# A change to a kernel

A Trainium2 kernel in Tile. Each change is traced through the code before it is run; then its result is given, and at the end why.

## The inputs

From the reference program:

~~~python
D_MODEL = 1024
BATCH = 1
SEQ = 512
DEPTH = 2
A_HEADS = 4
A_HEAD_DIM = 64
A_WIDTH = A_HEADS * 2 * A_HEAD_DIM
Q_BLOCK = 128
B_WIDTH = 512
B_GROUPS = 4
B_GROUP_DIM = B_WIDTH // B_GROUPS
B_CHUNK = 128
C_HEADS = 8
C_HEAD_DIM = 64
C_WIDTH = C_HEADS * C_HEAD_DIM
C_PATTERNS = ((128, 1), (512, 4), (2048, 16))
C_BLOCK = 128
N_BRANCH = 3
BRANCH_WIDTH = 512
IN_COLS = 4 * A_WIDTH + 3 * B_WIDTH + 4 * C_WIDTH + N_BRANCH * D_MODEL
ROPE_THETA = 500000.0
ROPE_FRAC = 4
EPS = 1e-6
kernel_name = 'hybrid_diffattn_sgu_dilated_gated_merge'
_drawn_inputs = setup_inputs
def setup_inputs(seed: int = 0) -> dict:
    key = jax.random.key(seed)
    ks = jax.random.split(key, 16)
    f32 = jnp.float32
    x = jax.random.normal(ks[0], (BATCH, SEQ, D_MODEL), f32)
    positions = jnp.broadcast_to(jnp.arange(SEQ, dtype=jnp.int32)[None, :], (BATCH, SEQ))
    norm_g = 1.0 + 0.05 * jax.random.normal(ks[1], (DEPTH, D_MODEL), f32)
    w_in = jax.random.normal(ks[2], (DEPTH, D_MODEL, IN_COLS), f32) * D_MODEL ** -0.5
    lam_q1 = 0.1 * jax.random.normal(ks[3], (DEPTH, A_HEAD_DIM), f32)
    lam_k1 = 0.1 * jax.random.normal(ks[4], (DEPTH, A_HEAD_DIM), f32)
    lam_q2 = 0.1 * jax.random.normal(ks[5], (DEPTH, A_HEAD_DIM), f32)
    lam_k2 = 0.1 * jax.random.normal(ks[6], (DEPTH, A_HEAD_DIM), f32)
    subln_g = 1.0 + 0.05 * jax.random.normal(ks[7], (DEPTH, 2 * A_HEAD_DIM), f32)
    sgu_ln_g = 1.0 + 0.05 * jax.random.normal(ks[8], (DEPTH, B_WIDTH), f32)
    sgu_ln_b = 0.02 * jax.random.normal(ks[9], (DEPTH, B_WIDTH), f32)
    sgu_w = jax.random.normal(ks[10], (DEPTH, B_GROUPS, B_CHUNK, B_CHUNK), f32) * B_CHUNK ** -0.5
    sgu_b = 1.0 + 0.1 * jax.random.normal(ks[11], (DEPTH, B_GROUPS, B_CHUNK), f32)
    w_branch = jax.random.normal(ks[12], (DEPTH, N_BRANCH, BRANCH_WIDTH, D_MODEL), f32) * BRANCH_WIDTH ** -0.5
    w_out = jax.random.normal(ks[13], (DEPTH, D_MODEL, D_MODEL), f32) * (2.0 * D_MODEL) ** -0.5
    final_g = 1.0 + 0.05 * jax.random.normal(ks[14], (D_MODEL,), f32)
    return {'x': x, 'positions': positions, 'norm_g': norm_g, 'w_in': w_in,
            'lam_q1': lam_q1, 'lam_k1': lam_k1, 'lam_q2': lam_q2, 'lam_k2': lam_k2,
            'subln_g': subln_g, 'sgu_ln_g': sgu_ln_g, 'sgu_ln_b': sgu_ln_b,
            'sgu_w': sgu_w, 'sgu_b': sgu_b, 'w_branch': w_branch, 'w_out': w_out,
            'final_g': final_g}
def setup_inputs(seed=0):
    import zlib
    import numpy as np
    out = dict(_drawn_inputs(seed))
    spreads = {}
    factors = {'lam_q1': 2.984,
     'lam_k1': 3.338,
     'lam_q2': 3.522,
     'subln_g': 4.694,
     'sgu_ln_g': 8.0,
     'sgu_ln_b': 28.677,
     'sgu_b': 2.706}
    for name, (base, spread) in spreads.items():
        noise = np.random.default_rng([zlib.crc32(name.encode()), seed]).standard_normal(out[name].shape)
        drawn = base * np.exp(spread * noise) if base else spread * noise
        out[name] = __import__('jax').numpy.asarray(drawn.astype(out[name].dtype))
    for name, factor in factors.items():
        out[name] = (out[name] * factor).astype(out[name].dtype)
    return out
~~~

## The kernel

This version passes the check below. Parts that the changes do not touch are left out, as marked.

~~~python
import math
from functools import partial
from contextlib import ExitStack, contextmanager
import concourse.bass as bass
import concourse.tile as tile
from concourse import mybir
from concourse._compat import with_exitstack
from concourse.masks import make_identity
F32 = mybir.dt.float32
F32R = mybir.dt.float32r
BF16 = mybir.dt.bfloat16
I32 = mybir.dt.int32
AF = mybir.ActivationFunctionType
ALU = mybir.AluOpType
AX = mybir.AxisListType
PSUM = bass.MemoryType.PSUM
P = 128
D = 1024
S = 512
DEPTH = 2
KC = D // P
EPS = 1e-6
BIG = 3.0e38
GELU_C = math.sqrt(2.0 / math.pi)
C_AQ, C_AK, C_AV, C_AZ = 0, 512, 1024, 1536
C_U, C_VB, C_BZ = 2048, 2560, 3072
C_CQ, C_CK, C_CV, C_CZ = 3584, 4096, 4608, 5120
C_GL = 5632
BR_A, BR_B, BR_C = 0, 1, 2
RAWB = 2
PRIO = 300
LOMOD = 5
FIRST_G = 32
FILLS = 25
STEPS = ((0, 1), (2,), (3,))
PAIRS = (("q", 0, "k", 0), ("z", 0, "q", 1), ("k", 1, "z", 1), ("q", 2, "k", 2), ("z", 2, "q", 3), ("k", 3, "z", 3))
NEEDS = ((0,), (1, 2), (3,), (4, 5))
NEEDS_Z = (1, 2, 4, 5)
EIGHT = {("pp", br, i) for br in (BR_A, BR_C) for i in range(6) if (br, i) != (BR_C, 5)}
EIGHT |= {("bz2", 0), ("bz2", 2), ("gl2", BR_B, 0)}
def plan():
    start = [("vb",), ("val", BR_A), ("val", BR_C), ("pp", BR_A, 0)]
    a = [("pp", BR_A, 1), ("pp", BR_A, 2), ("u2", 0)] + [("pp", BR_A, i) for i in range(3, 6)]
    a += [("u2", 2), ("vbg", 0), ("bz2", 0), ("vbg", 1), ("pp", BR_C, 0), ("vbg", 2)]
    c = [("pp", BR_C, 1), ("vbg", 3), ("pp", BR_C, 2), ("vbn",)] + [("pp", BR_C, i) for i in range(3, 6)] + [("bz2", 2)]
    gl = [("gl2", n, d) for d in (0, 2, 4, 6) for n in (BR_B, BR_A, BR_C)]
    pb = [("pb", n, d) for d in (0, 2, 4, 6) for n in (BR_B, BR_A, BR_C)]
    end = gl[:1] + [("after", "C"), ("sgu",)] + gl[1:2]
    for i in range(12):
        end += [pb[i], ("pb", pb[i][1], pb[i][2] + 1)] + gl[i + 2 : i + 3]
    return start + a + [("after", "A")] + c + end + [("out",)]
COLS = {BR_A: (C_AQ, C_AK, C_AV, C_AZ), BR_C: (C_CQ, C_CK, C_CV, C_CZ)}
def pair_units(it, a, b):
    return [("T", a), ("T", b)] if it in EIGHT else [("S", a, b)]
# ... lines 55 to 75 left out
GROUPS = [u for it in plan() for u in item_units(it)]
UNITS = [u for g in GROUPS for u in ([("T", g[1]), ("T", g[2])] if g[0] == "S" else [g])]
NU = len(UNITS)
NSLOT = 6
@with_exitstack
def hybrid_kernel(ctx: ExitStack, tc, xT, posr, wpack, tabs, cvec, pvec, rvec, lamv, sguw, outT):
    nc = tc.nc
    V, A, G, T = nc.vector, nc.scalar, nc.gpsimd, nc.tensor
    SE = (G, V, G, G)
    def pool(name, bufs=1, **kw):
        return ctx.enter_context(tc.tile_pool(name=name, bufs=bufs, **kw))
    const = pool("const")
    wp = pool("wp")
    per = pool("per")
    att = pool("att")
    tmp = pool("tmp")
    sm = pool("sm", bufs=4)
    dr = pool("dr", space=bass.MemoryType.DRAM)
    pj_p = pool("pj", bufs=2, space=PSUM)
    s_p = pool("s", bufs=1, space=PSUM)
    to_p = pool("to", bufs=4, space=PSUM)
    def t2k(tag, bufs=2, dt=F32, name=None):
        return tmp.tile([P, S], dt, tag=tag, bufs=bufs, name=name or tag)
    def t4k(tag, bufs, dt=F32, name=None):
        return att.tile([P, 2, S], dt, tag=tag, bufs=bufs, name=name or tag)
    def ps_pj():
        return pj_p.tile([P, S], F32, tag="pj", name="ps_pj")
    def ps_s():
        return s_p.tile([P, 2, S], F32, tag="s", name="ps_s")
    def ps_to():
        return to_p.tile([P, S], F32, tag="to", name="ps_to")
    raws, slots = {}, []
    newest = [None, None]
    @contextmanager
    def behind_weights():
        with tc.issue_after(newest[0]), tc.issue_after(newest[1]):
            yield
    made, used, loaded, split_up = [0], [0], [0], [0]
    def load():
        while loaded[0] < min(split_up[0] + RAWB, NU * DEPTH):
            raws[loaded[0]] = raw = wp.tile([P, 1024], F32, tag="raw", bufs=RAWB, name="raw")
            nc.sync.dma_start(out=raw, in_=wpack[loaded[0]])
            loaded[0] += 1
    def load_half(u, i):
        if i == 0:
            raws[u] = wp.tile([P, 1024], F32, tag="raw", bufs=RAWB, name="raw")
            loaded[0] += 1
        nc.sync.dma_start(out=raws[u][:, i * S : i * S + S], in_=wpack[u, :, i * S : i * S + S])
    def slot(src, dst=None):
        if dst is None:
            made[0] += 1
            hi = wp.tile([P, S], F32R, tag="whi", bufs=NSLOT, name="whi")
            lo = wp.tile([P, S], F32R, tag="wlo", bufs=NSLOT, name="wlo")
# ... lines 129 to 176 left out
    def ahead(n=NSLOT):
        while made[0] - used[0] < n:
            if next(wgen, 0) == 0:
                return
    def take(n):
        while len(slots) < n:
            next(wgen)
        out = slots[:n]
        del slots[:n]
        return out
    def spent(n):
        used[0] += n
        ahead()
    one = const.tile([P, 1], F32, name="one")
    V.memset(one, 1.0)
    A.activation(out=one, in_=one, func=AF.Copy)
    pv = const.tile([P, 42], F32, name="pv")
# ... lines 194 to 197 left out
    cv = const.tile([P, 12], F32, name="cv")
    posi = const.tile([P, 32], I32, name="posi")
    tab = const.tile([P, 2, S], F32, name="tab")
    xh = per.tile([P, KC, S], F32R, name="xh")
    xl = per.tile([P, KC, S], F32R, name="xl")
    mh = per.tile([P, 4, 4, 256], F32R, name="mh")
    ml = per.tile([P, 4, 4, 256], F32R, name="ml")
    class X:
        def __init__(self, first=False):
            self.first = first
            self.h = att.tile([P, KC, S], F32R, tag="vs", name="xuh")
            self.l = []
            self.f = []
            self.ss = t2k("ob", name="ssum")
            self.sq = {}
        def raw(self, kc):
            if kc % 2 == 0:
                self.f.append(t4k(("pth", "ptl")[kc // 4], 3, name="xf"))
            return self.f[kc // 2][:, kc % 2, :]
        def take(self, kc, l):
            xf = self.f[kc // 2][:, kc % 2, :]
            if kc % 2 == 0:
                self.l.append(t4k(("kh", "q")[kc // 4], 2, F32R, name="xul"))
            xl_ = self.l[kc // 2][:, kc % 2, :]
            A.activation(out=self.h[:, kc, :], in_=xf, func=AF.Copy, scale=ng[:, l, kc : kc + 1])
            V.scalar_tensor_tensor(
                out=xl_, in0=xf, scalar=ng[:, l, kc : kc + 1], in1=self.h[:, kc, :].bitcast(F32), op0=ALU.mult,
                op1=ALU.subtract,
            )
            self.square(kc)
        def square(self, kc, c=slice(0, S), part=False):
            xf = self.f[kc // 2][:, kc % 2, c]
            if kc == 0:
                A.activation(out=self.ss[:, c], in_=xf, func=AF.Square)
            else:
                sq = t2k("t1", name="sq")
                A.activation(out=sq[:, c], in_=xf, func=AF.Square)
                if part and kc >= KC - 2:
                    self.sq[kc] = sq
                    return
                (V if kc == KC - 1 or self.first or c.start else G).tensor_tensor(out=self.ss[:, c], in0=self.ss[:, c], in1=sq[:, c], op=ALU.add)
        def pair(self, kc):
            return self.h[:, kc, :], self.l[kc // 2][:, kc % 2, :]
    x0 = X(True)
# ... lines 242 to 245 left out
    ident = const.tile([P, P], F32, name="ident")
    make_identity(nc, ident)
    ones = const.tile([P, P], F32, name="ones")
    V.memset(ones, 1.0)
    mhalf = const.tile([P, 4], F32, name="mhalf")
    V.memset(mhalf, -0.5)
    cosr = const.tile([P, S], F32, name="cosr")
    sinr = const.tile([P, S], F32, name="sinr")
    neglam = const.tile([P, DEPTH], F32, name="neglam")
    sg = const.tile([P, DEPTH], F32, name="sg")
    def tables():
# ... lines 257 to 261 left out
        hl = sm.tile([P, 2, 32], F32R, tag="r32", bufs=1, name="r32r")
# ... lines 263 to 265 left out
        V.tensor_copy(out=ang, in_=posi)
        V.tensor_scalar(out=ang, in0=ang, scalar1=cv[:, 0:1], scalar2=None, op0=ALU.mult)
        V.tensor_copy(out=hl[:, 0, :], in_=ang)
        V.tensor_tensor(out=hl[:, 1, :], in0=ang, in1=hl[:, 0, :].bitcast(F32), op=ALU.subtract)
        def frac(t, k, mg):
            G.tensor_scalar(out=k, in0=t, scalar1=mg, scalar2=mg, op0=ALU.add, op1=ALU.subtract)
            G.tensor_tensor(out=t, in0=t, in1=k, op=ALU.subtract)
# ... lines 273 to 279 left out
        V.tensor_reduce(out=turns, in_=t.rearrange("p (i c) -> p c i", i=10), axis=AX.X, op=ALU.add)
        frac(turns, kk, M0)
        A.activation(out=sn, in_=turns, func=AF.Sin, scale=2.0 * math.pi)
        G.tensor_scalar(out=nsn, in0=sn, scalar1=-1.0, scalar2=None, op0=ALU.mult)
        V.scalar_tensor_tensor(out=m, in0=turns, scalar=-1.0, in1=turns, op0=ALU.mult, op1=ALU.max)
        A.activation(out=cs, in_=m, func=AF.Sin, scale=-2.0 * math.pi, bias=cv[:, 1:2])
        trig = dr.tile([3, 8, S], F32, name="trig")
# ... lines 287 to 292 left out
    def lambdas():
# ... lines 294 to 299 left out
        le = const.tile([P, DEPTH * 2], F32, name="le")
# ... lines 301 to 304 left out
        A.activation(out=le, in_=le, func=AF.Exp)
# ... lines 306 to 319 left out
    def rms_sum(sqs):
        n = sqs[0].shape[-1] // P
        ps2 = ps_s()
# ... lines 323 to 325 left out
        sums = [ps2[:, b % 2 if n == 2 else 0, b : b + 1] for b in range(n)]
# ... lines 327 to 330 left out
        ro = sm.tile([P, 4], F32, tag="ro", name="ro")[:, :n]
        for o, p in [(ro, ps2[:, 0, :n])] if n == 4 else [(ro[:, b : b + 1], sums[b]) for b in range(n)]:
            V.tensor_scalar(out=o, in0=p, scalar1=1.0 / D, scalar2=EPS, op0=ALU.mult, op1=ALU.add)
        rp = sm.tile([P, 4], F32, tag="rp", bufs=2, name="rp")[:, :n]
        G.tensor_tensor(out=rp, in0=ro, in1=mhalf[:, :n], op=ALU.pow)
        return rp
    def rms_spread(rp):
        n = rp.shape[-1]
        dg = t2k("ob", name="dg")[:, : n * P]
        V.tensor_tensor(
            out=dg.rearrange("p (b j) -> p b j", b=n), in0=ident.unsqueeze(1).to_broadcast([P, n, P]),
            in1=rp.unsqueeze(2).to_broadcast([P, n, P]), op=ALU.mult,
        )
        bc = ps_s()[:, 1, : n * P]
        T.matmul(bc, lhsT=ones, rhs=dg, start=True, stop=True)
        return bc
    def mm3(ps, wh, wl, mh, ml, first, last):
        T.matmul(ps, lhsT=wh, rhs=mh, start=first, stop=False)
        T.matmul(ps, lhsT=wh, rhs=ml, start=False, stop=False)
        T.matmul(ps, lhsT=wl, rhs=mh, start=False, stop=last)
    def split(dst_h, dst_l, src, e=V):
        A.activation(out=dst_h, in_=src, func=AF.Copy)
        e.tensor_tensor(out=dst_l, in0=src, in1=dst_h.bitcast(F32), op=ALU.subtract)
    def proj_T(ps, src):
        for i, (wh, wl) in enumerate(take(2)):
            wh, wl = (w.rearrange("p (k c) -> p k c", k=4) for w in (wh, wl))
            for k in range(4):
                kc = 4 * i + k
                mm3(ps, wh[:, k, :], wl[:, k, :], *src(kc), kc == 0, kc == KC - 1)
                if k == 3:
                    spent(1)
                yield 0.65
    def proj_M(banks, src, at):
        for k2 in range(4):
            for i, (wh, wl) in enumerate(take(2)):
                kc = 2 * k2 + i
                mh_, ml_ = src(kc)
                for tb in range(4):
                    ts = slice(tb * P, (tb + 1) * P)
                    T.matmul(banks[tb], lhsT=mh_[:, ts], rhs=wh, start=kc == 0, stop=False)
                    T.matmul(banks[tb], lhsT=ml_[:, ts], rhs=wh, start=False, stop=False)
                    T.matmul(banks[tb], lhsT=mh_[:, ts], rhs=wl, start=False, stop=kc == KC - 1)
                    if tb == 3:
                        spent(1)
                    yield 0.65
                if kc in at:
                    at[kc]()
    def xs(kc):
        return xh[:, kc, :], xl[:, kc, :]
    swap = list(range(8, 16)) + list(range(0, 8)) + list(range(16, 32))
    def rope(z, out):
        sh = t2k("ob", name="rsh")
        V.stream_shuffle(out=sh, in_=z, mask=swap)
        V.tensor_tensor(out=out, in0=z, in1=cosr, op=ALU.mult)
        G.tensor_tensor(out=sh, in0=sh, in1=sinr, op=ALU.mult)
        G.tensor_tensor(out=out, in0=out, in1=sh, op=ALU.add)
        return out
    def silu2(ps, z=None):
        if z is None:
            z = t2k("z", 5)
        th = t2k("z", 5, name="th")
        A.activation(out=th, in_=ps, func=AF.Tanh, scale=0.5)
        V.scalar_tensor_tensor(out=z, in0=th, scalar=1.0, in1=ps, op0=ALU.add, op1=ALU.mult)
        return z
    def gelu2(z, out):
        n = z.shape[-1]
        w = t2k("t1", name="gw")[:, :n]
        th = t2k("z", 5, name="gth")[:, :n]
        A.activation(out=w, in_=z, func=AF.Square)
        V.scalar_tensor_tensor(out=w, in0=w, scalar=1.0 / 0.044715, in1=z, op0=ALU.add, op1=ALU.mult)
        A.activation(out=th, in_=w, func=AF.Tanh, scale=0.044715 * GELU_C)
        V.scalar_tensor_tensor(out=out, in0=th, scalar=1.0, in1=z, op0=ALU.add, op1=ALU.mult)
    HALF = (slice(0, 64), slice(64, 128))
    LT, RT = slice(0, 256), slice(256, 512)
    def mixes(xf):
        todo = []
        def rest():
            for h, i, m in todo:
                split(mh[:, i, 2 * h : 2 * h + 2, :], ml[:, i, 2 * h : 2 * h + 2, :], m)
            todo.clear()
# ... lines 411 to 423 left out
        yield
    def seven(bank=ps_to):
        def prod(src):
            ((wh, wl),) = take(1)
            wh, wl = (w.rearrange("p (k c) -> p k c", k=4) for w in (wh, wl))
            ps = bank()[:, :256]
            for k in range(4):
                mm3(ps, wh[:, k, :], wl[:, k, :], *src(k), k == 0, k == 3)
                if k == 3:
                    spent(1)
                yield 0.325
            return ps
        def quarter(i, c):
            return lambda k: (xh[:, 4 * i + k, c], xl[:, 4 * i + k, c])
        def mixed(i):
            return lambda k: (mh[:, i, k, :], ml[:, i, k, :])
# ... lines 440 to 442 left out
        def add(out, ps, o, e=V):
            e.tensor_tensor(out=out, in0=ps, in1=o, op=ALU.add)
        p = yield from prod(quarter(0, LT))
        A.activation(out=e1, in_=p, func=AF.Copy)
# ... lines 447 to 449 left out
        A.activation(out=z2[:, LT], in_=p, func=AF.Copy)
# ... lines 451 to 461 left out
    def layer(l, xu, parts):
        last = l == DEPTH - 1
        done = set()
        qk = {}
# ... lines 466 to 470 left out
        def new_y(name="yf"):
            return att.tile([P, 4, S], F32, tag="yf", bufs=3, name=name)
        def i_vb():
            sgu["vb"] = vb = new_y("vb")
            sgu["uz"] = [t4k(t, 3, name="uz") for t in ("pth", "ptl")]
            st = sm.tile([P, 4, 6], F32, tag="st", bufs=1, name="st")
            def norm_sum():
                norm["rst"] = rms_sum([xu.ss])
            def spread():
                bc = rms_spread(norm["rst"])
                norm["rbc"] = rbc = t2k("sh", name="rbc")
                A.activation(out=rbc, in_=bc, func=AF.Copy)
            banks = [ps_to() for _ in range(4)]
            yield from proj_M(banks, xu.pair, {1: norm_sum, 4: spread})
            mv = sm.tile([P, 4, 2], F32, tag="mv", bufs=1, name="mv")
            rv = sm.tile([P, 4, 1], F32, tag="rv", bufs=1, name="rv")
            sgu["norm"] = st, mv, rv
            for tb in range(4):
                A.activation(out=vb[:, tb, :], in_=banks[tb], func=AF.Copy, scale=norm["rst"][:, tb : tb + 1])
        def prepare(kc):
            with behind_weights():
                xsc = xu.f[kc // 2][:, kc % 2, :]
                V.scalar_tensor_tensor(
                    out=xsc, in0=xsc, scalar=ng[:, l, kc : kc + 1], in1=norm["rbc"], op0=ALU.mult, op1=ALU.mult
                )
                if kc:
                    split_x(kc - 1)
        def split_x(kc):
            split(xh[:, kc, :], xl[:, kc, :], xu.f[kc // 2][:, kc % 2, :])
        def mix(kc):
            with behind_weights():
                if kc == 0:
                    split_x(KC - 1)
                    norm["mix"] = mixes(xu.f)
                next(norm["mix"])
                if kc == KC - 1:
                    next(norm["mix"])
                    if l == 0:
                        lambdas()
                if kc == 2:
                    gating()
        def pair(it, use, bank=ps_pj):
            if it not in EIGHT:
                z = yield from seven(bank)
            for i in range(2):
                if it in EIGHT:
                    ps = ps_pj()
                    yield from proj_T(ps, xs)
                    use(i, ps, False)
                else:
                    use(i, z[i], True)
        def i_after(name):
            while name not in done:
                yield 1e6
        def i_u2(g):
            yield from pair(("u2", g), lambda i, z, own: gelu2(z, sgu["uz"][g // 2][:, i, :]))
        def i_vbg(tb):
            st, mv, rv = sgu["norm"]
            o = sgu["vb"][:, tb, :]
            gelu2(o, o)
            V.bn_stats(out=st[:, tb, :], in_=o)
            V.bn_aggr(out=mv[:, tb, :], in_=st[:, tb : tb + 1, :])
            return
            yield
        def i_vbn():
# ... lines 536 to 539 left out
            nb = sm.tile([P, 4], F32, tag="nb", bufs=1, name="nb")
# ... lines 541 to 547 left out
        def i_bz2(g):
            def use(i, z, own):
                uz = sgu["uz"][g // 2][:, i, :]
                G.tensor_tensor(out=uz, in0=uz, in1=silu2(z, z if own else None), op=ALU.mult)
            yield from pair(("bz2", g), use)
        def i_sgu():
            vb, uz = sgu["vb"], sgu["uz"]
            t = att.tile([P, 2, 4, S], F32R, tag="vs", name="yB")
# ... lines 556 to 577 left out
        def gating():
            sgu["w"] = add, wc = [att.tile([P, S], F32, tag="kl", bufs=2, name="sgw") for _ in range(2)]
            with behind_weights():
                nc.scalar.dma_start(out=add, in_=rvec[l : l + 1, :].partition_broadcast(P))
                nc.scalar.dma_start(out=wc, in_=sguw[l])
            w4 = wc.rearrange("p (g t) -> p g t", g=4)
            G.affine_select(
                out=w4, in_=w4, pattern=[[0, 4], [1, P]], base=0, channel_multiplier=-1, compare_op=ALU.is_ge,
                fill=0.0,
            )
        def gating_add():
            add, wc = sgu["w"]
            pw = ps_s()[:, 0, :]
            T.matmul(pw, lhsT=ones, rhs=wc, start=True, stop=True)
            for g in range(4):
                gs = slice(g * P, (g + 1) * P)
                V.scalar_tensor_tensor(
                    out=add[:, gs], in0=pw[:, gs], scalar=ln[:, l, 1, g : g + 1], in1=add[:, gs], op0=ALU.mult,
                    op1=ALU.add,
                )
        def i_val(br):
            if br == BR_A:
                val[br] = v = new_y("va")
                ps2 = ps_s()
                banks = [ps_pj(), ps_pj(), ps2[:, 0, :], ps2[:, 1, :]]
                yield from proj_M(banks, xu.pair, {kc: partial(prepare, kc) for kc in range(KC)})
                for tb in range(4):
                    A.activation(
                        out=v[:, tb, :], in_=banks[tb], func=AF.Copy, scale=norm["rst"][:, tb : tb + 1]
                    )
                return
            banks = [ps_to() for _ in range(4)]
            yield from proj_M(banks, xu.pair, {kc: partial(mix, kc) for kc in range(KC)})
            val[br] = v = att.tile([P, 4, 8, P], F32R, tag="vs", name="vs")
            for tb in range(4):
                p8 = banks[tb].rearrange("p (h e) -> p h e", h=8)
                r, o = norm["rst"][:, tb : tb + 1], v[:, tb]
                A.activation(out=o[:, :, 0:64], in_=p8, func=AF.Copy, scale=r)
                V.scalar_tensor_tensor(
                    out=o[:, :, 64:128], in0=p8, scalar=r, in1=o[:, :, 0:64].bitcast(F32), op0=ALU.mult,
                    op1=ALU.subtract,
                )
            gating_add()
        def i_pp(br, i):
            def use(n, ps, own):
                kind, h = PAIRS[i][2 * n : 2 * n + 2]
                if kind == "z":
                    qk[br, h, "z"] = silu2(ps, ps if own else None)
                    return
                t1 = rope(ps, ps if own else t2k("z", 5, name="t1"))
                hl = qk[br, h, kind] = t4k("q" if kind == "q" else "kh", 2, F32R, name=kind)
                split(hl[:, 0, :], hl[:, 1, :], t1)
            yield from pair(("pp", br, i), use, ps_to if (br, i) == (BR_A, 0) else ps_pj)
        gth, acc = {}, {}
        def i_gl2(n, d):
            def use(i, z, own):
                th = z if own else t2k("z", 5, name="gth")
                A.activation(out=th, in_=z, func=AF.Tanh, scale=0.5)
                gth[n, d + i] = th
            yield from pair(("gl2", n, d), use, ps_pj if (n, d) in ((BR_B, 0), (BR_A, 0)) else ps_to)
        def take_y(n):
            tags = ("kh", "q") if n == BR_A else ("pth", "ptl")
            hl = [[t4k(t, 2 if n == BR_A else 3, F32R, name="y") for _ in range(2)] for t in tags]
            yhl[n] = hl
            for h in range(4):
                split(hl[0][h // 2][:, h % 2, :], hl[1][h // 2][:, h % 2, :], ny[n][:, h, :])
        wbs = {}
        def i_pb(n, d):
            if d == 0 and n != BR_B:
                take_y(n)
            if d % 2 == 0:
# ... lines 649 to 665 left out
            if n == BR_C:
                if d % 2 == 0:
                    if d < 6:
                        t = att.tile([P, 2, 2, S], F32R, tag="yf", bufs=3, name="mg")
# ... lines 670 to 674 left out
        def merged(kc):
            return mg[kc // 2][0][:, kc % 2, :], mg[kc // 2][1][:, kc % 2, :]
# ... lines 677 to 709 left out
        def final(c):
            x_ = xn[0]
            bc = rms_spread(rms_sum([x_.ss[:, c], x_.sq[KC - 2][:, c], x_.sq[KC - 1][:, c]]))
            for e in range(KC):
                xf = x_.f[e // 2][:, e % 2, c]
                V.scalar_tensor_tensor(out=xf, in0=xf, scalar=fg[:, e : e + 1], in1=bc, op0=ALU.mult, op1=ALU.mult)
                (nc.sync, nc.scalar)[e % 2].dma_start(out=outT[e, :, c], in_=xf)
        fns = {
            "vb": i_vb, "vbg": i_vbg, "vbn": i_vbn, "after": i_after, "u2": i_u2, "bz2": i_bz2, "sgu": i_sgu, "val": i_val, "pp": i_pp, "gl2": i_gl2, "pb": i_pb, "out": i_out,
        }
        def dense(items):
            for it in items:
                yield from fns[it[0]](*it[1:])
                done.add(it)
        late, ons = [], []
        def scores(br, h, step, r0=None):
            q, k = qk[br, h, "q"], qk[br, h, "k"]
            pss = ps_s()
            at, w0 = {}, 0
            for i in step:
                at[i] = slice(w0, w0 + (i + 1) * P)
                w0 = at[i].stop
            for i in step:
                qs = slice(i * P, (i + 1) * P)
                W = (i + 1) * P
                for t, (a, b) in enumerate(((0, 1), (1, 0), (0, 0))):
                    for m in range(2):
                        with tc.high_priority(offset=PRIO):
                            T.matmul(
                                pss[:, m, at[i]], lhsT=q[HALF[m], a, qs], rhs=k[HALF[m], b, :W], start=t == 0,
                                stop=t == 2,
                            )
            pr = t4k("pr", 2)
            rds = {}
            for i in step:
                W = (i + 1) * P
                nm = sm.tile([P, 2], F32, tag="nm", name="nm")
                den = sm.tile([P, 2], F32, tag="den", name="den")
                for m in range(2):
                    o = pr[:, m, at[i]]
                    V.tensor_tensor_reduce(
                        out=o, in0=pss[:, m, at[i]], in1=tab[:, 0 if br == BR_A else 1, S - W :], op0=ALU.add,
                        op1=ALU.min, scale=-0.125, scalar=BIG, accum_out=nm[:, m : m + 1],
                    )
                    A.activation(
                        out=o, in_=o, func=AF.Exp, scale=-1.0, bias=nm[:, m : m + 1], accum_out=den[:, m : m + 1],
                    )
                rds[i] = rd = sm.tile([P, 2], F32, tag="rd", name="rd") if r0 is None else r0[:, i, :]
                V.reciprocal(out=rd, in_=den)
                if br == BR_A:
                    c = sm.tile([P, 1], F32, tag="c", name="c")
                    V.tensor_scalar(
                        out=c, in0=den[:, 0:1], scalar1=rd[:, 1:2], scalar2=neglam[:, l : l + 1], op0=ALU.mult,
                        op1=ALU.mult,
                    )
                    V.scalar_tensor_tensor(
                        out=pr[:, 0, at[i]], in0=pr[:, 1, at[i]], scalar=c, in1=pr[:, 0, at[i]], op0=ALU.mult,
                        op1=ALU.add,
                    )
                else:
                    for m in range(2):
                        o = pr[:, m, at[i]]
                        A.activation(out=o, in_=o, func=AF.Copy, scale=rd[:, m : m + 1])
            return {i: (pr[:, :, at[i]], rds[i]) for i in step}
        def transposed(pr, m, i):
            pt = ps_to().rearrange("p (j q) -> p j q", j=4)
            for j in range(i + 1):
                T.transpose(pt[:, j, :], pr[:, m, j * P : (j + 1) * P], ident)
            return pt[:, : i + 1, :]
        def attention_a(fill):
            v = val[BR_A]
            yf = new_y()
            ny[BR_A] = yf
            prev = None
            for n in range(13):
                cur = None
                if n < 12:
                    h, step = n // 3, STEPS[n % 3]
                    need(*(("pp", BR_A, i_) for i_ in NEEDS[h]))
                    if n % 3 == 0:
                        po = ps_to().rearrange("p (i e) -> p i e", i=4)
                        r0 = sm.tile([P, 4, 2], F32, tag="r0", bufs=2, name="r0")
                        so = sm.tile([P, 4], F32, tag="so", bufs=2, name="so")
                    cur = (h, scores(BR_A, h, step, r0), po, r0, so)
                    fill()
                if prev is not None:
                    h, prs, po_, r0_, so_ = prev
                    pTs = {}
                    for i, (pr, rd) in prs.items():
                        pt = transposed(pr, 0, i)
                        pTs[i] = pT = att.tile([P, 4, P], F32, tag="pth", bufs=3, name="pT")
                        A.activation(out=pT[:, : i + 1, :], in_=pt, func=AF.Copy)
                    if late and 0 not in prs:
                        late.pop(0)()
                    fill()
                    for i, pT in pTs.items():
                        for j in range(i + 1):
                            T.matmul(
                                po_[:, i, :], lhsT=pT[:, j, :], rhs=v[:, j, h * P : (h + 1) * P], start=j == 0,
                                stop=j == i,
                            )
                        junk = tmp.tile([P, P], BF16, tag="junk", bufs=1, name="junk")
                        A.activation(
                            out=junk, in_=po_[:, i, :], func=AF.Square, scale=r0_[:, i, 0:1],
                            accum_out=so_[:, i : i + 1],
                        )
                    if 3 in prs:
                        G.tensor_scalar(out=so_, in0=so_, scalar1=1.0 / P, scalar2=EPS, op0=ALU.mult, op1=ALU.add)
                        G.tensor_tensor(out=so_, in0=so_, in1=mhalf, op=ALU.pow)
                        G.tensor_tensor(out=so_, in0=so_, in1=r0_[:, :, 0], op=ALU.mult)
                        def scaled(po_=po_, r0_=so_):
                            on = t2k("ob", name="on").rearrange("p (i e) -> p i e", i=4)
                            for i in range(4):
                                A.activation(out=on[:, i, :], in_=po_[:, i, :], func=AF.Copy, scale=r0_[:, i : i + 1])
                            return on
                        def finish(h=h):
                            on = ons.pop()
                            need(("pp", BR_A, NEEDS_Z[h]))
                            pt = ps_to()
                            for b in range(4):
                                T.transpose(pt[:, b * P : (b + 1) * P], on[:, b, :], ident)
                            V.scalar_tensor_tensor(
                                out=yf[:, h, :], in0=pt, scalar=sg[:, l : l + 1], in1=qk[BR_A, h, "z"], op0=ALU.mult,
                                op1=ALU.mult,
                            )
                        late.extend((lambda: ons.append(scaled()), finish))
                prev = cur
            fill()
        def attention_c(fill):
            yf = new_y()
            ny[BR_C] = yf
            prev = None
            for n in range(13):
                cur = None
                if n < 12:
                    h, step = n // 3, STEPS[n % 3]
                    need(*(("pp", BR_C, i_) for i_ in NEEDS[h]))
                    if n % 3 == 0:
                        po = [ps_to() for _ in range(2)]
                    if n % 3 < 2:
                        pts = []
                        for m in range(2):
                            ph = att.tile([P, 4, 256], F32R, tag="pth", bufs=3, name="pth")
                            pl = att.tile([P, 4, 256], F32R, tag="ptl", bufs=3, name="ptl")
                            for t in (ph, pl):
                                G.memset(t[:, step[0] + 1, 0:P].bitcast(F32), 0.0)
                            pts.append((ph, pl))
                    cur = (h, scores(BR_C, h, step), po, pts)
                    fill()
                if late:
                    late.pop(0)()
                if prev is not None:
                    h, prs, po_, pts_ = prev
                    for m in range(2):
                        for i, (pr, _) in prs.items():
                            pt = transposed(pr, m, i)
                            o = slice((i % 2) * P, (i % 2 + 1) * P)
                            split(pts_[m][0][:, : i + 1, o], pts_[m][1][:, : i + 1, o], pt)
                        fill(0.5)
                    i = max(prs)
                    if i % 2:
                        need(("val", BR_C))
                        v = val[BR_C]
                        c = slice((i - 1) * P, (i + 1) * P)
                        for m in range(2):
                            for j in range(i + 1):
                                for s_, pt in enumerate(pts_[m]):
                                    T.matmul(
                                        po_[m][:, c], lhsT=v[:, j, 2 * h + m, :], rhs=pt[:, j, :],
                                        start=j + s_ == 0, stop=j == i and s_ == 1,
                                    )
                    if i == 3:
                        need(("pp", BR_C, NEEDS_Z[h]))
                        ob = t2k("ob")
                        for m in range(2):
                            A.activation(out=ob[HALF[m]], in_=po_[m][64:128], func=AF.Copy)
                            V.tensor_tensor(out=ob[HALF[m]], in0=po_[m][0:64], in1=ob[HALF[m]], op=ALU.add)
                        V.scalar_tensor_tensor(
                            out=yf[:, h, :], in0=ob, scalar=0.5, in1=qk[BR_C, h, "z"], op0=ALU.mult, op1=ALU.mult
                        )
                prev = cur
        stream = dense(parts)
        debt = [0.0]
        def pull():
            return next(stream, None)
        def need(*its):
            for it in its:
                while it not in done:
                    debt[0] -= pull()
        def run(fn, budget, name):
            debt[0] = 0.0
            def fill(w=1.0):
                debt[0] += budget / FILLS * w
                while debt[0] > 0:
                    debt[0] -= pull()
            fn(fill)
            done.add(name)
        def cost(first, after):
            flat = {"vbn": 0.0, "vbg": 0.0}
            items = parts[parts.index(first) + 1 : parts.index(after)]
            return sum(flat.get(it[0], 10.4 if it in EIGHT else 9.1) for it in items)
# ... lines 911 to 916 left out
    x1d = dr.tile([KC, P, S], F32, name="x1d")
# ... lines 918 to 940 left out
def _pack(i):
# ... lines 942 to 972 left out
    return {
        "in_xT": c(i["x"].reshape(S, D).T).reshape(KC, P, S),
        "in_posr": c(np.tile(i["positions"].reshape(16, 32), (8, 1))),
# ... lines 976 to 983 left out
def kernel(**inputs):
# ... lines 985 to 990 left out
    args = [
        nc.dram_tensor(name, a.shape, mybir.dt.from_np(a.dtype), kind="ExternalInput").ap()
        for name, a in arrays.items()
    ]
    args.append(nc.dram_tensor("out_0", (KC, P, S), F32, kind="ExternalOutput").ap())
# ... lines 996 to 1001 left out
~~~

## The check

Each version is built for the chip and then run in the instruction-level simulator with its race detector on. The run must end, and the outputs must be finite and agree with the reference within bounds. A version can fail by a data race, a semaphore race, a deadlock, NaN or inf, wrong values, a read of memory that it has not written, or a refusal by the build. The simulator fills memory that was never written with NaN and refuses most reads of bytes that still belong to an earlier tile. Tile gives a tile its slot at its first write; tiles of one tag take their slots in the order in which the code first writes them, while other ready work may be reordered; a deadlock over slots is found when the kernel is built.

## Change 1, to the kernel above

~~~diff
--- before.py
+++ after.py
@@ -31,8 +31,9 @@
 PRIO = 300
 LOMOD = 5
 FIRST_G = 32
-FILLS = 25
-STEPS = ((0, 1), (2,), (3,))
+FILLS = 17
+STEPS = ((0, 1, 2), (3,))
+NS = len(STEPS)
 PAIRS = (("q", 0, "k", 0), ("z", 0, "q", 1), ("k", 1, "z", 1), ("q", 2, "k", 2), ("z", 2, "q", 3), ("k", 3, "z", 3))
 NEEDS = ((0,), (1, 2), (3,), (4, 5))
 NEEDS_Z = (1, 2, 4, 5)
@@ -93,7 +94,7 @@
     dr = pool("dr", space=bass.MemoryType.DRAM)
     pj_p = pool("pj", bufs=2, space=PSUM)
     s_p = pool("s", bufs=1, space=PSUM)
-    to_p = pool("to", bufs=4, space=PSUM)
+    to_p = pool("to", bufs=3, space=PSUM)
     def t2k(tag, bufs=2, dt=F32, name=None):
         return tmp.tile([P, S], dt, tag=tag, bufs=bufs, name=name or tag)
     def t4k(tag, bufs, dt=F32, name=None):
@@ -101,9 +102,13 @@
     def ps_pj():
         return pj_p.tile([P, S], F32, tag="pj", name="ps_pj")
     def ps_s():
-        return s_p.tile([P, 2, S], F32, tag="s", name="ps_s")
+        return s_p.tile([P, 3, S], F32, tag="s", name="ps_s")
     def ps_to():
         return to_p.tile([P, S], F32, tag="to", name="ps_to")
+    turn = [0]
+    def ps_gl():
+        turn[0] += 1
+        return ps_to() if turn[0] % 4 else ps_s()[:, 0, :]
     raws, slots = {}, []
     newest = [None, None]
     @contextmanager
@@ -480,7 +485,7 @@
                 bc = rms_spread(norm["rst"])
                 norm["rbc"] = rbc = t2k("sh", name="rbc")
                 A.activation(out=rbc, in_=bc, func=AF.Copy)
-            banks = [ps_to() for _ in range(4)]
+            banks = [ps_to() for _ in range(3)] + [ps_pj()]
             yield from proj_M(banks, xu.pair, {1: norm_sum, 4: spread})
             mv = sm.tile([P, 4, 2], F32, tag="mv", bufs=1, name="mv")
             rv = sm.tile([P, 4, 1], F32, tag="rv", bufs=1, name="rv")
@@ -598,15 +603,15 @@
         def i_val(br):
             if br == BR_A:
                 val[br] = v = new_y("va")
-                ps2 = ps_s()
-                banks = [ps_pj(), ps_pj(), ps2[:, 0, :], ps2[:, 1, :]]
+                ps3 = ps_s()
+                banks = [ps3[:, b, :] for b in range(3)] + [ps_pj()]
                 yield from proj_M(banks, xu.pair, {kc: partial(prepare, kc) for kc in range(KC)})
                 for tb in range(4):
                     A.activation(
                         out=v[:, tb, :], in_=banks[tb], func=AF.Copy, scale=norm["rst"][:, tb : tb + 1]
                     )
                 return
-            banks = [ps_to() for _ in range(4)]
+            banks = [ps_to() for _ in range(3)] + [ps_pj()]
             yield from proj_M(banks, xu.pair, {kc: partial(mix, kc) for kc in range(KC)})
             val[br] = v = att.tile([P, 4, 8, P], F32R, tag="vs", name="vs")
             for tb in range(4):
@@ -634,7 +639,7 @@
                 th = z if own else t2k("z", 5, name="gth")
                 A.activation(out=th, in_=z, func=AF.Tanh, scale=0.5)
                 gth[n, d + i] = th
-            yield from pair(("gl2", n, d), use, ps_pj if (n, d) in ((BR_B, 0), (BR_A, 0)) else ps_to)
+            yield from pair(("gl2", n, d), use, ps_pj if (n, d) in ((BR_B, 0), (BR_A, 0)) else ps_gl)
         def take_y(n):
             tags = ("kh", "q") if n == BR_A else ("pth", "ptl")
             hl = [[t4k(t, 2 if n == BR_A else 3, F32R, name="y") for _ in range(2)] for t in tags]
@@ -725,30 +730,35 @@
         def scores(br, h, step, r0=None):
             q, k = qk[br, h, "q"], qk[br, h, "k"]
             pss = ps_s()
-            at, w0 = {}, 0
-            for i in step:
-                at[i] = slice(w0, w0 + (i + 1) * P)
-                w0 = at[i].stop
-            for i in step:
-                qs = slice(i * P, (i + 1) * P)
-                W = (i + 1) * P
+            pr = t4k("pr", 2)
+            if step == (3,):
+                at = {(m, 3): pss[:, 2 * m, :] for m in range(2)}
+                to = {3: pr}
+                runs = (((0, 3), (1, 3)),)
+            else:
+                pr1 = t2k("sh", name="pr1").rearrange("p (m k) -> p m k", m=2)
+                at = {(m, 0): pss[:, 2 * m, 0:P] for m in range(2)}
+                at |= {(m, 1): pss[:, 1, 256 * m : 256 * m + 256] for m in range(2)}
+                at |= {(m, 2): pss[:, 2 * m, P:S] for m in range(2)}
+                to = {0: pr[:, :, 0:P], 1: pr1, 2: pr[:, :, P:S]}
+                runs = ((0, 1), (1, 0)), ((0, 2), (1, 2)), ((0, 0), (1, 1))
+            for run_ in runs:
                 for t, (a, b) in enumerate(((0, 1), (1, 0), (0, 0))):
-                    for m in range(2):
+                    for m, i in run_:
                         with tc.high_priority(offset=PRIO):
                             T.matmul(
-                                pss[:, m, at[i]], lhsT=q[HALF[m], a, qs], rhs=k[HALF[m], b, :W], start=t == 0,
-                                stop=t == 2,
+                                at[m, i], lhsT=q[HALF[m], a, i * P : (i + 1) * P], rhs=k[HALF[m], b, : (i + 1) * P],
+                                start=t == 0, stop=t == 2,
                             )
-            pr = t4k("pr", 2)
             rds = {}
             for i in step:
                 W = (i + 1) * P
                 nm = sm.tile([P, 2], F32, tag="nm", name="nm")
                 den = sm.tile([P, 2], F32, tag="den", name="den")
                 for m in range(2):
-                    o = pr[:, m, at[i]]
+                    o = to[i][:, m, :]
                     V.tensor_tensor_reduce(
-                        out=o, in0=pss[:, m, at[i]], in1=tab[:, 0 if br == BR_A else 1, S - W :], op0=ALU.add,
+                        out=o, in0=at[m, i], in1=tab[:, 0 if br == BR_A else 1, S - W :], op0=ALU.add,
                         op1=ALU.min, scale=-0.125, scalar=BIG, accum_out=nm[:, m : m + 1],
                     )
                     A.activation(
@@ -763,14 +773,14 @@
                         op1=ALU.mult,
                     )
                     V.scalar_tensor_tensor(
-                        out=pr[:, 0, at[i]], in0=pr[:, 1, at[i]], scalar=c, in1=pr[:, 0, at[i]], op0=ALU.mult,
+                        out=to[i][:, 0, :], in0=to[i][:, 1, :], scalar=c, in1=to[i][:, 0, :], op0=ALU.mult,
                         op1=ALU.add,
                     )
                 else:
                     for m in range(2):
-                        o = pr[:, m, at[i]]
+                        o = to[i][:, m, :]
                         A.activation(out=o, in_=o, func=AF.Copy, scale=rd[:, m : m + 1])
-            return {i: (pr[:, :, at[i]], rds[i]) for i in step}
+            return {i: (to[i], rds[i]) for i in step}
         def transposed(pr, m, i):
             pt = ps_to().rearrange("p (j q) -> p j q", j=4)
             for j in range(i + 1):
@@ -781,12 +791,12 @@
             yf = new_y()
             ny[BR_A] = yf
             prev = None
-            for n in range(13):
+            for n in range(4 * NS + 1):
                 cur = None
-                if n < 12:
-                    h, step = n // 3, STEPS[n % 3]
+                if n < 4 * NS:
+                    h, step = n // NS, STEPS[n % NS]
                     need(*(("pp", BR_A, i_) for i_ in NEEDS[h]))
-                    if n % 3 == 0:
+                    if n % NS == 0:
                         po = ps_to().rearrange("p (i e) -> p i e", i=4)
                         r0 = sm.tile([P, 4, 2], F32, tag="r0", bufs=2, name="r0")
                         so = sm.tile([P, 4], F32, tag="so", bufs=2, name="so")
@@ -797,9 +807,9 @@
                     pTs = {}
                     for i, (pr, rd) in prs.items():
                         pt = transposed(pr, 0, i)
-                        pTs[i] = pT = att.tile([P, 4, P], F32, tag="pth", bufs=3, name="pT")
+                        pTs[i] = pT = att.tile([P, 4, P], F32, tag=("ptl", "pth", "pth", "ptl")[i], bufs=3, name="pT")
                         A.activation(out=pT[:, : i + 1, :], in_=pt, func=AF.Copy)
-                    if late and 0 not in prs:
+                    if late:
                         late.pop(0)()
                     fill()
                     for i, pT in pTs.items():
@@ -839,54 +849,54 @@
             yf = new_y()
             ny[BR_C] = yf
             prev = None
-            for n in range(13):
+            for n in range(4 * NS + 1):
                 cur = None
-                if n < 12:
-                    h, step = n // 3, STEPS[n % 3]
+                if n < 4 * NS:
+                    h, step = n // NS, STEPS[n % NS]
                     need(*(("pp", BR_C, i_) for i_ in NEEDS[h]))
-                    if n % 3 == 0:
-                        po = [ps_to() for _ in range(2)]
-                    if n % 3 < 2:
-                        pts = []
-                        for m in range(2):
-                            ph = att.tile([P, 4, 256], F32R, tag="pth", bufs=3, name="pth")
-                            pl = att.tile([P, 4, 256], F32R, tag="ptl", bufs=3, name="ptl")
-                            for t in (ph, pl):
-                                G.memset(t[:, step[0] + 1, 0:P].bitcast(F32), 0.0)
-                            pts.append((ph, pl))
-                    cur = (h, scores(BR_C, h, step), po, pts)
+                    cur = (h, scores(BR_C, h, step))
                     fill()
                 if late:
                     late.pop(0)()
                 if prev is not None:
-                    h, prs, po_, pts_ = prev
-                    for m in range(2):
-                        for i, (pr, _) in prs.items():
+                    h, prs = prev
+                    for i, (pr, _) in prs.items():
+                        if i % 2 == 0:
+                            pts = []
+                            for m in range(2):
+                                ph = att.tile([P, 4, 256], F32R, tag="pth", bufs=3, name="pth")
+                                pl = att.tile([P, 4, 256], F32R, tag="ptl", bufs=3, name="ptl")
+                                for t in (ph, pl):
+                                    G.memset(t[:, i + 1, 0:P].bitcast(F32), 0.0)
+                                pts.append((ph, pl))
+                        for m in range(2):
                             pt = transposed(pr, m, i)
                             o = slice((i % 2) * P, (i % 2 + 1) * P)
-                            split(pts_[m][0][:, : i + 1, o], pts_[m][1][:, : i + 1, o], pt)
+                            split(pts[m][0][:, : i + 1, o], pts[m][1][:, : i + 1, o], pt)
                         fill(0.5)
-                    i = max(prs)
-                    if i % 2:
+                        if i % 2 == 0:
+                            continue
                         need(("val", BR_C))
                         v = val[BR_C]
-                        c = slice((i - 1) * P, (i + 1) * P)
+                        po = ps_to().rearrange("p (m c) -> p m c", m=2)
                         for m in range(2):
                             for j in range(i + 1):
-                                for s_, pt in enumerate(pts_[m]):
+                                for s_, pt in enumerate(pts[m]):
                                     T.matmul(
-                                        po_[m][:, c], lhsT=v[:, j, 2 * h + m, :], rhs=pt[:, j, :],
+                                        po[:, m, :], lhsT=v[:, j, 2 * h + m, :], rhs=pt[:, j, :],
                                         start=j + s_ == 0, stop=j == i and s_ == 1,
                                     )
-                    if i == 3:
-                        need(("pp", BR_C, NEEDS_Z[h]))
-                        ob = t2k("ob")
+                        c = slice((i - 1) * P, (i + 1) * P)
+                        if i == 1:
+                            ob = t2k("ob")
                         for m in range(2):
-                            A.activation(out=ob[HALF[m]], in_=po_[m][64:128], func=AF.Copy)
-                            V.tensor_tensor(out=ob[HALF[m]], in0=po_[m][0:64], in1=ob[HALF[m]], op=ALU.add)
-                        V.scalar_tensor_tensor(
-                            out=yf[:, h, :], in0=ob, scalar=0.5, in1=qk[BR_C, h, "z"], op0=ALU.mult, op1=ALU.mult
-                        )
+                            A.activation(out=ob[HALF[m], c], in_=po[64:128, m, :], func=AF.Copy)
+                            V.tensor_tensor(out=ob[HALF[m], c], in0=po[0:64, m, :], in1=ob[HALF[m], c], op=ALU.add)
+                        if i == 3:
+                            need(("pp", BR_C, NEEDS_Z[h]))
+                            V.scalar_tensor_tensor(
+                                out=yf[:, h, :], in0=ob, scalar=0.5, in1=qk[BR_C, h, "z"], op0=ALU.mult, op1=ALU.mult
+                            )
                 prev = cur
         stream = dense(parts)
         debt = [0.0]
~~~

### Trace

1. Hunks in order.
- Constants: `STEPS = ((0, 1, 2), (3,))`, `NS = 2`, `FILLS = 17`.
- Pool "to" goes from 4 to 3 slots; `ps_s` from 2 to 3 banks; new `ps_gl` mixes "to" and "s".
- `i_vb`, `i_val(BR_C)`: three "to" plus one "pj". `i_val(BR_A)`: three banks of "s" plus one "pj".
- `i_gl2` takes `ps_gl`.
- `scores`: new `at`, `to`, `runs`; `pr1` in tag "sh".
- `attention_a`: 9 trips, `pT` over "ptl"/"pth", `late` popped on every trip.
- `attention_c`: `pts` made per even i, one `po` bank per odd i, `ob` filled in halves.

2. Space. PSUM: pj 2 + s 3 + to 3 = 8 banks, which fits. `pr1` is [128, 512] fp32, the size of `rbc`, so "sh" does not grow; `rbc` is last read in `prepare`, before attention. `pT` is 2 KiB in 4 KiB slots.

3. Accumulation groups in `scores`. The Trainium skill, "PSUM — Partial Sum Buffer", states that a start clears the written-bits of its whole bank on the quadrants written, so two open groups that each begin with a start may not share one. Run 1: (0,1) in bank 1, columns 0:256; (1,0) in bank 2, 0:128. Run 2: (0,2) in bank 0, 128:512; (1,2) in bank 2, 128:512. Run 3: (0,0) in bank 0, 0:128; (1,1) in bank 1, 256:512. Step (3,): banks 0 and 2. Each run pairs different banks, and a bank's second group starts after its first has stopped. That page has matmuls completing in program order, and a start leaves data alone. Widths 128, 256, 384, 512 equal `(i + 1) * P`.

4. Row tiles. `HALF[0]` and `HALF[1]` are different row tiles, and the same skill page warns that two row tiles writing one bank at once collide and that software must synchronise them. Which tiles write each bank?
- Bank 0: (0,2), (0,0), both m = 0.
- Bank 2: (1,0), (1,2), both m = 1.
- Bank 1: `pss[:, 1, 256 * m : 256 * m + 256]`, m = 0 in run 1 and m = 1 in run 3.
Before the change `pss[:, m, at[i]]` tied each bank to one row tile. Now bank 1 of one tile gets both, on all 128 output partitions. All 18 matmuls are written before any reader. The last write of (0,1) is matmul 5 and the first of (1,1) is matmul 14. No printed line puts a wait between them: Tile gives two TensorE instructions queue order only, which is not enough across row tiles. Eight matmuls between give distance in time, not a synchronising edge. The exposure arises at A, n = 0, the first call of `scores`.

5. Start-up slots. `i_vb` holds 3 "to" and 1 "pj", while `norm_sum` and `spread` use "s". `i_val(BR_A)` takes "s" after `rbc` is copied out, plus the other "pj". `i_val(BR_C)` waits for the copies of `i_vb`, which need only `rst`. No cycle forms; `lambdas` is left out.

6. Tag "to" in `attention_a`, 3 slots. n = 1: three `pt`, each freed by its copy into `pT`, then `po0` first written. n = 2: one `pt`, the i = 3 matmuls. n = 3: three `pt` rotate through two slots beside `po0`; `late.pop` runs `scaled`, which frees `po0`; `po1` is written. n = 4: `finish` takes a `pt`. Peak need is within 3.
Does `lambda: ons.append(scaled())` bind the right head? It is queued at n = 2 and popped at n = 3; `scaled` is redefined only at n = 4, after that trip's pop. Head 3's pair is popped at C n = 0 and 1. The binding holds.

7. Tags "pth"/"ptl" in A. One `uz` sits in each. `pT` for i = 1, 2 take the other two "pth" slots, i = 0 one "ptl" slot. Their readers follow `fill()`, whose items write `uz` only. At the next step-0 trip the slots are already read. Three of three, with no cycle.

8. Tags in C. n = 1: i = 0 memsets pair set X (2 "pth", 2 "ptl"); i = 1 splits and runs the matmuls that read X; i = 2 memsets set Y, which needs X released. X's readers are written earlier. Y is filled for i = 3 at n = 2 through the surviving `pts`. With `uz` the count is 3. Coverage for X: rows j = 0, 1; columns 0:128 come from the split (j = 0) and the memset (j = 1), columns 128:256 from i = 1. For Y: row 3 is zeroed, rows 0 to 2 split at i = 2, rows 0 to 3 at i = 3. Every byte read is written.

9. `po` in C. `po[:, m, :]` is 256 columns of one bank; m = 0 stops before m = 1 starts, and both use all 128 rows, so one row tile. The reads `po[64:128, m, :]` (ScalarE) and `po[0:64, m, :]` (VectorE) lie in different quadrants, and the add has one PSUM input. Clean.

10. Tag "ob", 2 slots. `ob` now lives from i = 1 (n = 1) to i = 3 (n = 2), columns 0:256 then 256:512, complete before the `yf` write. In between, `rope` takes `rsh`. The last `on` is written at C n = 0 and freed by `finish` at n = 1, written before `ob`. One slot stays free for `rsh`; `seven` is partly left out, so its tags are not counted. In A, `on` is held from n = 3 to n = 4 across `need` and `fill`, again leaving one slot.

11. Tags "pr", "sh", "rd". `pr` of step 0 is read at the next trip while the step-3 `pr` takes the second slot. `pr1` occurs every second trip with 2 slots. In C "rd" has three tiles per call in 4 slots, each read at once.

12. `ps_gl`. The items using it come after `("after", "C")`, so "s" is free of scores. In the printed part of `seven`, products are copied or added out soon after; lines 447 to 461 and `i_out` are left out, so the number of "to" tiles live there cannot be counted against 3. The `FILLS` arithmetic (lines 911 to 916) is likewise left out; A calls `fill` 8 + 8 + 1 = 17 times, matching the constant, and C spends 8 + 8 = 16.

13. Weighing. The groups, coverage and printed slot counts close. One access stays open: bank 1 of `pss`, written by row tile 0 and then by row tile 64 with queue order alone between them, at the first step-0 call of `scores`. A slot deadlock with "to" at 3 would be met earlier, at build, but no printed line shows one; it rests on code left out. A pass remains likely enough if run 2, placed between the two groups, counts as separation. The forecast is a PSUM bank conflict on bank 1, with a pass next and a deadlock third.

Verdict before the run: it fails with a data race (chance of passing: 40 in 100).

### Result

The version failed with a data race.

~~~text
PsumBankConflict: PSUM bank conflict (core 0): PE WRITE(ps_s_874) and the earlier PE WRITE(ps_s_874) both use PSUM bank 3, partitions 0-31, and nothing orders them: the earlier instruction is PE instruction #374 and engine PE is only synchronized with PE instructions through #353. PSUM collision: two Tensor Engine matmuls from different row tiles (stationary operands at SBUF partitions 0 and 64, tiling mode 64x128) write the same PSUM bank quadrant (partitions 0-127 and 0-127) without ordering. The PE array runs different row tiles of one tiling mode concurrently; on trn2 this is NRT error 1004 (PSUM_COLLISION) at 4 or more fp32 columns per matmul and silently wrong sums at 1-2 columns.
Prior Instruction I-881 :  PE Matmult out=[dt.float32@ps_s_874_set+512:[[1536, 128], [1, 256]]] in=[dt.float32r@k_863_set:[[1024, 64], [1, 256]], dt.float32r@q_819_set+128:[[1024, 64], [1, 128]]] start_tensor_calc=False stop_tensor_calc=True tile_size=(64, 128) tile_position=(0, 0) 
Current Instruction I-890 :  PE Matmult out=[dt.float32@ps_s_874_set+768:[[1536, 128], [1, 256]]] in=[dt.float32r@k_863_set+66048:[[1024, 64], [1, 256]], dt.float32r@q_819_set+65664:[[1024, 64], [1, 128]]] start_tensor_calc=True stop_tensor_calc=False tile_size=(64, 128) tile_position=(64, 0) 
~~~

## Trying a fix

Step 4 found this fault: I-881, row tile 0, is (0, 1)'s last matmul in `ps_s_874` at +512; I-890, row tile 64, opens (1, 1) at +768. Both use that tile's middle bank. VectorE's read of (0, 1), moved between, must supply the wait.

~~~diff
--- before.py
+++ after.py
@@ -743,5 +743,15 @@
                 to = {0: pr[:, :, 0:P], 1: pr1, 2: pr[:, :, P:S]}
                 runs = ((0, 1), (1, 0)), ((0, 2), (1, 2)), ((0, 0), (1, 1))
+            nms = {}
+            def low(m, i):
+                if i not in nms:
+                    nms[i] = sm.tile([P, 2], F32, tag="nm", name="nm")
+                V.tensor_tensor_reduce(
+                    out=to[i][:, m, :], in0=at[m, i], in1=tab[:, 0 if br == BR_A else 1, S - (i + 1) * P :],
+                    op0=ALU.add, op1=ALU.min, scale=-0.125, scalar=BIG, accum_out=nms[i][:, m : m + 1],
+                )
             for run_ in runs:
+                if run_ == ((0, 0), (1, 1)):
+                    low(0, 1)
                 for t, (a, b) in enumerate(((0, 1), (1, 0), (0, 0))):
                     for m, i in run_:
@@ -753,15 +763,11 @@
             rds = {}
             for i in step:
-                W = (i + 1) * P
-                nm = sm.tile([P, 2], F32, tag="nm", name="nm")
                 den = sm.tile([P, 2], F32, tag="den", name="den")
                 for m in range(2):
                     o = to[i][:, m, :]
-                    V.tensor_tensor_reduce(
-                        out=o, in0=at[m, i], in1=tab[:, 0 if br == BR_A else 1, S - W :], op0=ALU.add,
-                        op1=ALU.min, scale=-0.125, scalar=BIG, accum_out=nm[:, m : m + 1],
-                    )
+                    if (m, i) != (0, 1):
+                        low(m, i)
                     A.activation(
-                        out=o, in_=o, func=AF.Exp, scale=-1.0, bias=nm[:, m : m + 1], accum_out=den[:, m : m + 1],
+                        out=o, in_=o, func=AF.Exp, scale=-1.0, bias=nms[i][:, m : m + 1], accum_out=den[:, m : m + 1],
                     )
                 rds[i] = rd = sm.tile([P, 2], F32, tag="rd", name="rd") if r0 is None else r0[:, i, :]
~~~

VectorE's read waits for (0, 1); the first (1, 1) matmul must wait for that read, since Tile orders two engines on one bank. This orders the row tiles. Tag "nm" is first written for i = 1, then 0 and 2, three tiles in four slots. The first run stopped at its first `scores` call, so later values and races remain untested, and the new schedule could expose slot pressure. A pass is more likely. Chance of passing: 77 in 100.

The patched version passed the check.

The run confirms the cause: the VectorE read now stands between the two row tiles' writes to the middle bank. The patch cures the fault and keeps the three-bank layout; it was not run on a chip. It gives up writing all 18 score matmuls before any reader. No other printed group of `pss` mixes row tiles in one bank.

## Why change 1 failed

The Trainium skill, "PSUM — Partial Sum Buffer", states that different row tiles may not write one bank at once and that software must synchronise them; queue order in TensorE is not enough. The original `pss[:, m, at[i]]` gave each row tile its own bank. On trn2 a real overlap gives error 1004 at 256 columns.

The trace in hindsight. Step 4 decided it, by the right cause. Step 12 is false in two details that do not touch the verdict: part of the arithmetic on `FILLS` is printed, in `debt[0] += budget / FILLS * w`, and the calls that set `budget` are not shown; and line 450, the copy into `z2[:, LT]`, is printed between the left-out lines of `seven`. In step 11 the three "rd" tiles belong to a step-0 call; a call with step `(3,)` makes one. Step 5 calls `lambdas` left out, though two lines of its body are printed.

The first result settles the doubt in step 13: run 2 does not count as ordering. The build finished, so three "to" slots gave no slot deadlock; the patched version also keeps three and passed.

Steps 5, 10 and 12 rested partly on left-out lines and said so. The coverage claims of steps 8 to 10 were likely not reached by the first run; the patched version's pass agrees with them.

To carry over. When matmul outputs are repacked into PSUM banks and the operands start at different partitions (here 0 and 64), list the row tile of every writer per bank and quadrant.
